# A change to a kernel

A Trainium2 kernel in raw Bass. Each change is traced through the code before it is run; then its result is given, and at the end why.

## The inputs

From the reference program:

~~~python
D_MODEL = 1024
BATCH = 1
SEQ = 256
DEPTH = 1
MLA_HEADS = 8
MLA_Q_RANK = 384
MLA_KV_RANK = 256
MLA_NOPE = 64
MLA_ROPE = 32
MLA_V = 64
ROPE_BASE = 10000.0
DIFF_HEADS = 4
DIFF_D = 64
IN_SPLITS = (MLA_Q_RANK, MLA_KV_RANK, MLA_ROPE,
             2 * DIFF_HEADS * DIFF_D, 2 * DIFF_HEADS * DIFF_D, DIFF_HEADS * 2 * DIFF_D)
IN_WIDTH = sum(IN_SPLITS)
IN_OFFSETS = tuple(int(v) for v in np.cumsum(IN_SPLITS)[:-1])
REL_BUCKETS = 32
REL_MAX_DIST = 128
MEM_LEN = 256
MEM_HEADS = 4
MEM_HEAD_DIM = D_MODEL // MEM_HEADS
D_FF = 2816
Q_BLOCK = 128
ALPHA = (2.0 * DEPTH) ** 0.25
BETA = (8.0 * DEPTH) ** -0.25
LN_EPS = 1e-5
RMS_EPS = 1e-6
DEPTH_2 = 2
HEAD_DIM = 64
N_HEADS = D_MODEL // HEAD_DIM
HEADS_A = (N_HEADS * 3) // 8
HEADS_B = N_HEADS // 4
HEADS_C = N_HEADS - HEADS_A - HEADS_B
D_A = HEADS_A * HEAD_DIM
D_B = HEADS_B * HEAD_DIM
D_C = HEADS_C * HEAD_DIM
D_MIX = D_A + D_B + D_C
D_PROJ = 2 * D_A + 2 * D_B + 3 * D_C
CONV_A_WIDTH = 31
CONV_C_WIDTH = 3
def setup_inputs(seed=0):
    out = dict(first_inputs(seed))
    for name, value in second_inputs(seed + 1).items():
        if name != "x":
            out[name + "_2"] = value
    for name, value in third_inputs(seed + 2).items():
        if name != "x":
            out[name + "_3"] = value
    return out
def setup_inputs(seed=0):
    import zlib
    import numpy as np
    out = dict(_drawn_inputs(seed))
    spreads = {}
    factors = {'q_norm_g': 8.0,
     'kv_norm_g': 8.0,
     'lam_q1': 3.017,
     'lam_k1': 4.56,
     'lam_q2': 2.973,
     'lam_k2': 4.108,
     'diff_norm_g': 3.338,
     'b_gate': 4.084,
     'norm1_g_3': 8.0,
     'q_norm_g_3': 8.0,
     'k_norm_g_3': 8.0,
     'conv_b_3': 8.0,
     'd_skip_3': 200.0,
     'ssd_norm_g_3': 8.0,
     'norm2_g_3': 8.0,
     'w_peer_q_3': 3.755,
     'peer_keys1_3': 3.769,
     'peer_keys2_3': 3.819,
     'peer_u_3': 4.098,
     'peer_v_3': 3.735}
    for name, (base, spread) in spreads.items():
        noise = np.random.default_rng([zlib.crc32(name.encode()), seed]).standard_normal(out[name].shape)
        drawn = base * np.exp(spread * noise) if base else spread * noise
        out[name] = __import__('jax').numpy.asarray(drawn.astype(out[name].dtype))
    for name, factor in factors.items():
        out[name] = (out[name] * factor).astype(out[name].dtype)
    return out
~~~

## The kernel

This version passes the check below. Parts that the changes do not touch are left out, as marked.

~~~python
import math
from contextlib import ExitStack
import numpy as np
import concourse.bass as bass
from concourse import mybir
from concourse.alu_op_type import AluOpType as ALU
F32 = mybir.dt.float32
F32R = mybir.dt.float32r
U32 = mybir.dt.uint32
ACT = mybir.ActivationFunctionType
AX = mybir.AxisListType
P = 128
D = 1024
SEQ = 256
NT = SEQ // P
KD = D // P
# ... lines 17 to 22 left out
HALF = 512
# ... lines 24 to 39 left out
    def __init__(self, kind, slot, tile, cols, ends, split, widths=(), nk=0):
        self.kind, self.slot, self.tile, self.cols, self.split = kind, slot, tile, cols, split
# ... lines 42 to 46 left out
def plan():
    stages = {}
    slot = tile = 0
# ... lines 50 to 52 left out
        slot, tile = slot + len(cols), tile + len(ends)
    def tok(name, nk, widths, split=True):
        s = Stage("tok", 0, 0, [], [], split, nk=nk)
        cols, ends = [], []
        for w in widths:
            kper = s.per_slot(w)
            cols += [min(kper, nk - k) * w for k in range(0, nk, kper)]
            ends.append(len(cols))
        add(name, "tok", cols, ends, split, widths=tuple(widths), nk=nk)
    def rows(name, nk, split=False):
        add(name, "rows", [SLOT] * nk, [nk, nk], split)
    def feat(name, ntile, split=True):
# ... lines 65 to 68 left out
    feat("memk0", 1, False)
    tok("proj", KD, (384, 288, 512))
    feat("qkd", 2)
    tok("qb", Q_RANK // P, (384, 384), False)
    tok("kvb", KV_RANK // P, (512, 512), False)
    tok("gate", KD, (512,) * 4)
# ... lines 75 to 84 stand in the diff
        ffn(f"ffn{2 + 2 * l}")
        feat(f"cina{l}", 2)
        tok(f"bin{l}", KD, (512,))
        feat(f"cinb{l}", 2)
        rows(f"wout{l}", KD)
        ffn(f"ffn{3 + 2 * l}")
    tok("qkv", KD, (512,) * 6)
    tok("gatt", KD, (512, 512))
    tok("z", KD, (512,) * 4)
    tok("atto", KD, (512, 512), False)
    tok("dt", KD, (SSD_H,))
    feat("xbc", 8)
    tok("gssd", KD, (512, 512))
    rows("ssdo", INNER // P, True)
    tok("wo3", KD, (512, 512))
# ... lines 100 to 108 left out
    end = slot
    for i in reversed(range(slot)):
        if not order[i][0]:
            end = i
        run_end[i] = end
    return stages, slot, cols, order, run_end
STAGES, NSLOT, COLS, ORDER, RUN_END = plan()
ROWS = ["ln1", "bgate", "ln2", "ln3", "ln4",
# ... lines 117 to 149 left out
def pack_stream(x):
    out = np.zeros((NSLOT, P, SLOT), np.float32)
    def put_tok(name, w):
        s = STAGES[name]
        slot, c0 = s.slot, 0
        for wd in s.widths:
            kper = s.per_slot(wd)
            blk = w[:, c0:c0 + wd].reshape(s.nk, P, wd)
            for k0 in range(0, s.nk, kper):
                kk = min(kper, s.nk - k0)
                out[slot, :, :kk * wd] = blk[k0:k0 + kk].transpose(1, 0, 2).reshape(P, kk * wd)
                slot += 1
            c0 += wd
# ... lines 163 to 166 left out
    def put_ffn(name, w1, w3, w2):
        s = STAGES[name].slot
        a = w1.reshape(KD, P, NF, P).transpose(2, 1, 0, 3).reshape(NF, P, D)
        b = w3.reshape(KD, P, NF, P).transpose(2, 1, 0, 3).reshape(NF, P, D)
        c = w2.reshape(NF, P, D)
# ... lines 172 to 178 left out
    put_tok("proj", np.concatenate([w[:, :q0], w[:, q0 + 1024:]], axis=1))
    qk = [w[:, q0 + j * 512:q0 + (j + 1) * 512].reshape(D, 8, DIFF_D)[:, QD_ORDER].reshape(D, 512) for j in (0, 1)]
    put_feat("qkd", np.concatenate(qk, axis=1))
    put_tok("gate", x["w_gate"][0])
    put_tok("qb", x["w_q_b"][0])
    put_tok("kvb", x["w_kv_b"][0])
    put_tok("upm", x["w_up_mla"][0])
    put_tok("upd", x["w_up_diff"][0])
# ... lines 187 to 193 stand in the diff
        w = x["w_in_2"][l]
        b0 = 2 * D_A
        c = np.concatenate([w[:, :b0], w[:, b0 + 2 * D_B:]], axis=1)
        put_feat(f"cina{l}", c[:, :D])
        put_feat(f"cinb{l}", c[:, D:])
        put_tok(f"bin{l}", w[:, b0:b0 + 2 * D_B])
        out[STAGES[f"wout{l}"].slot:STAGES[f"wout{l}"].ends[0]] = x["w_out_2"][l].reshape(KD, P, D)[WOUT_K]
    w = x["w_in_3"][0]
    c = 3072
    put_tok("qkv", w[:, :c])
    put_tok("z", w[:, c:c + 2048])
    put_feat("xbc", w[:, c + 2048:c + 6144])
    put_tok("dt", w[:, c + 6144:c + 6176])
    put_tok("gatt", w[:, c + 6176:c + 7200])
    put_tok("gssd", w[:, c + 7200:])
    put_tok("atto", x["w_attn_o_3"][0])
    s = STAGES["ssdo"]
    out[s.slot:s.ends[0]] = x["w_ssd_o_3"][0].reshape(INNER // P, P, D)
    put_tok("wo3", x["w_out_3"][0])
# ... lines 213 to 215 left out
    v = x["peer_v_3"][0].reshape(NKEY, NKEY, D)
# ... lines 217 to 256 left out
def pack_diag(x):
    out = np.zeros((2, P, NDIAG, P), np.float32)
    r = np.arange(P)
    for l in range(2):
        for f in range(3):
            c = slice(f * P, (f + 1) * P)
# ... lines 263 to 267 left out
def shape_constants():
# ... lines 269 to 273 left out
    for t in range(NT):
        dist = (t * P + r)[:, None] - j[None, :]
        c[:, K_MASK + t * SEQ:K_MASK + (t + 1) * SEQ] = np.where(dist >= 0, 0.0, NEG)
        c[:, K_DIST + t * SEQ:K_DIST + (t + 1) * SEQ] = np.where(dist >= 0, dist, -NEG)
# ... lines 278 to 291 left out
def build(nc, wstream, rows, mixrow, cols, diag, consts, relb, keys, x_tok, xT_in, memT_in, ws, out, tbuf):
    ctx = ExitStack()
    with ctx:
# ... lines 295 to 302 left out
        res = sb("res", [P, NT, D])
# ... lines 304 to 312 left out
        psum = ctx.enter_context(nc.psum_tensor("psum", [P, 8, HALF], F32))
# ... lines 314 to 336 left out
        def wait_lin(eng, g):
            if g > 0:
                for t in range(NT):
                    eng.wait_ge(S(f"lin_out{t}"), g)
# ... lines 341 to 345 left out
        def weights(pe, s, turn=0):
            split, o = ORDER[s]
            if split:
                pe.wait_ge(S("w_lo"), o + 1 + LOOP * turn)
                return wpair[:, 0, o % PAIRS], wpair[:, 1, o % PAIRS]
            pe.wait_ge(S(f"loaded{s % RING}"), 16 * (s // RING + 1))
            return (ring[:, s % RING],)
        class Splitter:
# ... lines 354 to 373 left out
            def cover(self, name, n=-1, more=2):
                st = STAGES[name]
                if st.split:
                    end = min(st.ends[n] + more, RUN_END[st.slot])
                    self.to(ORDER[end - 1][1] + 1)
            def begin(self, name, n=3):
                self.to(ORDER[STAGES[name].slot][1] + n)
            def step(self, n=1):
                self.to(self.at + n)
        def products(pe, out_, a, b, start, stop_, signal=None):
            terms = [(0, 0), (0, 1), (1, 0)] if len(a) == 2 else [(0, 0)]
            for n, (i, j) in enumerate(terms):
                last = n == len(terms) - 1
                mm = pe.matmul(out_, a[i], b[j], start=start and n == 0, stop=stop_ and last)
                if last and signal is not None:
                    mm.then_inc(S(signal), 1)
                else:
                    release(mm)
        def part(w, c):
            return [a[:, c] for a in w]
        def bank(g, t):
            return psum[:, 2 * (g % 2) + t, :]
        held = []
        def hold(slot):
            held.append(slot)
# ... lines 399 to 413 left out
        class Count:
            def __init__(self):
                self.at, self.of = 0, {}
            def take(self, name, n):
                self.of[name] = self.at
                self.at += n
                return self.of[name]
        groups = Count()
        QORDER = [("ln1", 4), ("cq", 3), ("q", 4), ("k", 4), ("o", 4), ("mix", 4), ("ln2", 4), ("memo", 4),
# ... lines 423 to 425 left out
        QORDER += [("norm1", 4), ("qk3", 8), ("oa3", 4), ("xs", 8), ("y3", 8), ("mix3", 4), ("norm2", 4),
                   ("peer", 2)]
        for name, n in QORDER:
            groups.take(name, n)
        Q = groups.of
# ... lines 431 to 437 stand in the diff
                if n not in ns:
                    continue
                g = s.tile + n
# ... lines 441 to 446 stand in the diff
                    for k in ks:
                        x_part(pe, k)
                    for t in range(NT):
# ... lines 450 to 460 stand in the diff
            s = STAGES[name]
            kper = s.per_slot(HALF)
            per = s.nk // kper
            n, j = i // per, i % per
            g = s.tile + n
            if j == 0:
                wait_lin(pe, g)
            ws_ = weights(pe, s.slot + i)
            ks = range(j * kper, (j + 1) * kper)
            for t in range(NT):
                for k in ks:
                    end = k == s.nk - 1
                    products(pe, piece_bank(t), src(k, t), part(ws_, slice((k - ks[0]) * HALF, (k - ks[0] + 1) * HALF)),
                             k == 0, end, f"lin_done{t}" if end else None)
# ... lines 475 to 483 stand in the diff
                for t in range(2):
                    for j in range(2):
                        slot = s.slot + 4 * n + 2 * t + j
                        w = weights(pe, slot)
                        for k in range(KD):
                            x_part(pe, k)
                            products(pe, (where or bank)(g, t)[:, j * SEQ:(j + 1) * SEQ],
                                     part(w, slice(k * P, (k + 1) * P)),
                                     [x_[:, k, :] for x_ in src], k == 0, k == KD - 1,
                                     f"lin_done{t}" if j == 1 and k == KD - 1 else None)
                        hold(slot)
                        between(slot + 1 - s.slot)
                    if t == 0 and middle is not None:
                        middle(n)
                if after is not None:
                    after(n)
        def pe_transpose(pe, name, srcs, ready=None, first=0):
            for i, group in enumerate(srcs, first):
# ... lines 502 to 506 left out
                for j, src in enumerate(group):
                    r = src.shape[-1]
                    mm = pe.transpose(psum[0:r, 6 + q % 2, j * P:(j + 1) * P], src, ident)
# ... lines 510 to 512 left out
        def out_transpose(eng, copy, parity, name, n, dst):
            for i in range(n) if isinstance(n, int) else n:
                q = Q[name] + i
                if q % 2 == parity:
                    eng.wait_ge(S("tr_done"), q + 1)
                    to, frm = dst(i, psum[:, 6 + q % 2, :])
                    copy(to, frm).then_inc(S(f"tr_out{parity}"), 1)
        def pairs(src, n=KD):
            return [[src[:, t, c * P:(c + 1) * P] for c in range(c0, min(c0 + 2, n)) for t in range(NT)]
                    for c0 in range(0, n, 2)]
        def into(dst, n=KD):
            def f(i, b):
                m = min(2, n - 2 * i)
                return dst[:, 2 * i:2 * i + m, :], b[:, 0:m * SEQ].rearrange("p (c s) -> p c s", c=m)
# ... lines 527 to 533 left out
        X_ORDER = ["ffn0", "ln1", "o", "mix", "ln2", "memo", "ln3", "n1_0", "mix_0", "n2_0", "n1_1", "mix_1", "n2_1", "norm1",
                   "mix3", "norm2"]
        def quarter(i):
            return slice(4 * (i % 2), 4 * (i % 2) + 4), tt(i // 2)
# ... lines 538 to 726 left out
        def dve_halves(dve, h, src, count):
            dve.tensor_copy(hpair[:, 0, h % 2, :], src).then_inc(S("hid_hi"), 1)
# ... lines 729 to 765 left out
        def dve_peer(dve, split):
# ... lines 767 to 779 left out
            def early_tile(k, i, wi):
# ... lines 781 to 783 left out
                if k < NA:
                    src = ga[:, bass.ds(k + 4 * i, 1), :].rearrange("p o s -> p (o s)")
                else:
                    src = whole(h)
                    g = gb[:, bass.ds(k - NA + 4 * i, 1), :].rearrange("p o s -> p (o s)")
                    dve.tensor_tensor(src, g, weight(k + 4 * i), ALU.mult).then_inc(S("hid_whole"), 1)
# ... lines 790 to 839 left out
        class Rows:
            def __init__(self, dve, chain, stage, scale):
                self.dve, self.chain, self.s, self.scale = dve, chain, STAGES[stage], scale
            def add(self, t, h):
                r = res[:, t, halves(h)]
                self.dve.wait_ge(S(f"lin_done{t}"), self.s.tile + h + 1)
# ... lines 846 to 915 left out
        def act_sqrt(act, name):
            i = NORMS.index(name)
            act.activation(spare, eps_col, ACT.Sqrt)
            for t in range(NT):
                one = slice(t, t + 1)
                if name in LAYER:
                    act.wait_ge(S("norm_ms"), 2 * LAYER.index(name) + t + 1)
                    act.activation(sd[:, one], ms[:, one], ACT.Sqrt).then_inc(S("norm_sd"), 1)
                    continue
                for h in range(2):
# ... lines 926 to 929 left out
                    act.activation(hn[:, t, halves(h)], res[:, t, halves(h)], ACT.Square,
                                   accum_out=ssq[:, t, h:h + 1]).then_inc(S("norm_sq"), 1)
                    act.wait_ge(S("norm_sq"), 4 * RMS.index(name) + 2 * t + h + 1)
                    if h == 0:
                        act.activation(part_ms[:, one], ssq[:, t, 0:1], ACT.Identity, bias=eps_col,
                                       scale=1.0 / D).then_inc(S("norm_part"), 1)
                    else:
                        act.wait_ge(S("norm_part"), 2 * RMS.index(name) + t + 1)
                        act.activation(sd[:, one], ssq[:, t, 1:2], ACT.Sqrt, bias=part_ms[:, one],
                                       scale=1.0 / D).then_inc(S("norm_sd"), 1)
        def pe_norm(pe, name, src):
            for i in range(4):
                pe.wait_ge(S("normed"), 4 * NORMS.index(name) + i + 1)
                q = Q[name] + i
                if i < 2 and q >= 2:
                    pe.wait_ge(S(f"tr_out{q % 2}"), q // 2)
                f, t = quarter(i)
                for j in range(4):
                    c = f.start + j
                    mm = pe.transpose(psum[:, quarter_bank(name, i), j * P:(j + 1) * P],
                                      src[:, i // 2, c * P:(c + 1) * P], ident)
                    if j == 0:
                        release(mm)
                mm.then_inc(S("tr_done"), 1)
        def conv(eng, chain, pad, acc, tiles, upto, taps, w0, b0=None):
            for k in range(upto):
                for f in tiles:
                    w = pcol[:, w0 + f * taps + k:w0 + f * taps + k + 1]
                    src = pad[:, f, k:k + SEQ]
                    if k == 0 and b0 is not None:
                        chain.mark(eng.tensor_scalar(acc[:, f, :], src, w, pcol[:, b0 + f:b0 + f + 1], ALU.mult, ALU.add))
                    elif k == 0:
                        chain.mark(eng.tensor_scalar(acc[:, f, :], src, w, None, ALU.mult))
                    else:
                        chain.wait(len(tiles) - 1)
                        chain.mark(eng.scalar_tensor_tensor(out=acc[:, f, :], in0=src, scalar=w, in1=acc[:, f, :],
# ... lines 966 to 973 left out
                return (i % 2 + 1) if self.causal else NT
        LB, PB, PTB = 18432, 19456, 20480
        def lbuf(i):
            return region(LB, 2, 2, SEQ)[:, i % 2]
        def pbuf(i):
# ... lines 979 to 987 stand in the diff
                        if a.bias is None:
                            pe.wait_ge(S("att_max"), u + i - 1)
                    for e in range(2):
                        h = a.heads(i // 2)[e]
                        w = a.nk(i) * P
                        qk = list(zip(a.qs(h, i % 2), a.ks(h)))
                        for m, (q, k) in enumerate(qk):
                            mm = pe.matmul(psum[:, 4 + i % 2, e * SEQ:e * SEQ + w], q, k[:, 0:w],
                                           start=(m == 0), stop=(m == len(qk) - 1))
                            if e == 0 and m == 0:
                                release(mm)
                    mm.then_inc(S("att_scores"), 1)
                    piece(i)
                j = i - 1
                if 0 <= j < n:
                    pe.wait_ge(S("att_exp"), u + j + 1)
                    if u + j >= 2:
                        pe.wait_ge(S("att_pt"), u + j - 1)
                    for e in range(2):
                        for k in range(a.nk(j)):
                            mm = pe.transpose(psum[:, 6 + j % 2, e * SEQ + k * P:e * SEQ + (k + 1) * P],
                                              pbuf(j)[:, e, k * P:(k + 1) * P], ident)
                    mm.then_inc(S("att_t"), 1)
                j = i - 2
                if 0 <= j < n:
                    pe.wait_ge(S("att_pt"), u + j + 1)
                    if u + j >= 2:
                        pe.wait_ge(S("att_out"), u + j - 1)
                    for e in range(2):
                        h = a.heads(j // 2)[e]
                        for k in range(a.nk(j)):
                            mm = pe.matmul(psum[:, j % 2, e * a.dv:(e + 1) * a.dv],
                                           ptbuf(j)[:, e, k * P:(k + 1) * P], a.vs(h, k),
                                           start=(k == 0), stop=(k == a.nk(j) - 1))
                    mm.then_inc(S("att_pv"), 1)
        def act_attn(act, a, amid=lambda i: None, behind=lambda i: None):
            n, u = a.units, a.u0
            for i in range(n + 1):
                if i < n:
                    w = a.nk(i) * P
                    act.wait_ge(S("att_max"), u + i + 1)
                    if u + i >= 2:
                        act.wait_ge(S("att_t"), u + i - 1)
                    if u + i >= 4:
                        act.wait_ge(S("att_out"), u + i - 3)
                    for e in range(2):
                        src = lbuf(i)[:, e, 0:w] if a.bias is not None else psum[:, 4 + i % 2, e * SEQ:e * SEQ + w]
                        ins = act.activation(pbuf(i)[:, e, 0:w], src, ACT.Exp, bias=nmax[:, i % 4, e:e + 1],
                                             scale=a.scale or 1.0, accum_out=ssum[:, i % 4, e:e + 1])
                    ins.then_inc(S("att_exp"), 1)
                amid(i)
                j = i - 1
                if j >= 0:
                    w = a.nk(j) * P
                    act.wait_ge(S("att_t"), u + j + 1)
                    if u + j >= 2:
                        act.wait_ge(S("att_pv"), u + j - 1)
                    act.copy(ptbuf(j)[:, :, 0:w],
                             psum[:, 6 + j % 2, :].rearrange("p (e k) -> p e k", e=2)[:, :, 0:w]).then_inc(S("att_pt"), 1)
                behind(i)
        def dve_attn(dve, chain, a, put, amid=lambda i: None, behind=lambda i: None):
            n, u = a.units, a.u0
            for i in range(n + 2):
                if i < n:
# ... lines 1052 to 1056 left out
                    if a.bias is None:
                        chain(dve.tensor_reduce(nmax[:, i % 4, :], sc, AX.X, ALU.max))
                        dve.tensor_scalar(nmax[:, i % 4, :], nmax[:, i % 4, :], -a.scale, None,
                                          ALU.mult).then_inc(S("att_max"), 1)
                    else:
                        a.bias(dve, chain, i, sc, lbuf(i)[:, :, 0:w])
                        dve.tensor_reduce(nmax[:, i % 4, :], lbuf(i)[:, :, 0:w], AX.X, ALU.max,
# ... lines 1064 to 1095 left out
        memT = gb[:, 0:8, :]
        mkT = [gb[:, 8:12, :], region(3072, 4, SEQ)]
        mvv = region(4096, NT, 1024)
        mqT = region(6144, KD, SEQ)
        mo = region(8192, NT, 1024)
# ... lines 1101 to 1201 left out
        MEM = Attn("mem", two, 4, False, lambda h, t: [mqT[:, 2 * h + c, tt(t)] for c in range(2)],
# ... lines 1203 to 1208 left out
        def _(sp):
# ... lines 1210 to 1218 left out
            while s < NSLOT:
                end = s
# ... lines 1221 to 1232 left out
            sp.dma_start(out.rearrange("b (t p) d -> p (b t) d", p=P), res[:, :, :]).then_inc(S("stored"), 16)
            sp.wait_ge(S("stored"), 16)
        @block.gpsimd
        def _(pool):
# ... lines 1237 to 1241 left out
            pool.dma_start(res[:, :, :], x_tok.rearrange("b (t p) d -> p (b t) d", p=P)).then_inc(S("x_res"), 16)
# ... lines 1243 to 1255 left out
            pool.dma_start(memT, memT_in).then_inc(S("c_mem"), 16)
# ... lines 1257 to 1260 left out
            for t in range(NT):
                src = bass.AP(tbuf.tensor, 1 + t * P, [[1, P], [512, 8], [1, SEQ]])
                pool.dma_start(dbias[:, t], src).then_inc(S("c_dbias"), 16)
# ... lines 1264 to 1297 left out
        def _(pe):
            X = [xpair[:, a] for a in (0, 1)]
            def xt(k, t):
                return [x_[:, k, tt(t)] for x_ in X]
            def of(b, c0=0):
                return lambda k, t: [b[:, c0 + k, tt(t)]]
# ... lines 1304 to 1310 left out
            def ln1_between(i):
                if i == 1:
                    pe.wait_ge(S("trow"), 1)
                if i == 2:
                    pe_norm(pe, "ln1", res)
            pe_feat(pe, "memk0", [memT], between=ln1_between, where=memk0_bank)
            x_comes("ln1")
            pe_tok(pe, "proj", xt)
# ... lines 1319 to 1325 left out
            pe_feat(pe, "qkd", X, middle=cq_groups)
            pe_transpose(pe, "cq", cqs[2:3], first=2)
            wait_tr(pe, Q["cq"] + 2)
            pe_tok(pe, "qb", of(ctT))
            wait_tr(pe, Q["cq"] + 3)
            pe_tok(pe, "kvb", of(ctT, 3))
            pe.wait_ge(S("roped"), 1)
            for name, src in (("q", qm), ("k", km)):
                pe_transpose(pe, name, [[src[:, t, h, :] for h in (2 * i, 2 * i + 1) for t in range(NT)]
# ... lines 1335 to 1338 left out
            pe_attn(pe, MLA, lambda i: pe_tok_piece(pe, "gate", xt, i))
            pe_attn(pe, DIFF, lambda i: pe_tok_piece(pe, "gate", xt, 8 + i // 2) if i % 2 == 0 else None)
# ... lines 1341 to 1344 left out
            pe_tok(pe, "gate", xt, (3,))
# ... lines 1346 to 1351 left out
            pe_feat(pe, "memk1", [memT], between=o_between)
            wait_tr(pe, Q["o"] + 4)
            pe_tok(pe, "upm", xt)
            pe_tok(pe, "upd", lambda k, t: xt(4 + k, t))
            def mix_between(i):
                if i == 1:
                    pe.wait_ge(S("mixed"), 1)
                    pe_transpose(pe, "mix", pairs(mix)[0:2])
                if i == 2:
                    pe_transpose(pe, "mix", pairs(mix)[2:4], first=2)
# ... lines 1362 to 1372 stand in the diff
            pe_tok(pe, "memo", xt)
            pe_norm(pe, "ln3", res)
            x_comes("ln3")
            pe_ffn(pe, "ffn1")
            for l in range(2):
                pe_norm(pe, f"n1_{l}", hn)
                x_comes(f"n1_{l}")
                pe_ffn(pe, f"ffn{2 + 2 * l}")
                pe_norm(pe, f"mix_{l}", hn)
                x_comes(f"mix_{l}")
                pe_feat(pe, f"cina{l}", X)
                pe_tok(pe, f"bin{l}", xt)
                pe_feat(pe, f"cinb{l}", X)
# ... lines 1386 to 1415 left out
                def wout(js):
                    ws_ = {j: weights(pe, st_out.slot + j)[0] for j in js}
                    for t in range(NT):
                        for n in range(2):
                            for j in js:
                                mm = pe.matmul(bank(st_out.tile + n, t), catT[:, WOUT_K[j], tt(t)],
                                               ws_[j][:, n * HALF:(n + 1) * HALF], start=(j == 0), stop=(j == KD - 1))
                                if j == KD - 1:
                                    mm.then_inc(S(f"lin_done{t}"), 1)
                                else:
                                    release(mm)
                    for j in js:
                        hold(st_out.slot + j)
# ... lines 1429 to 1444 left out
                pe_norm(pe, f"n2_{l}", hn)
                x_comes(f"n2_{l}")
                pe_ffn(pe, f"ffn{3 + 2 * l}")
            pe_norm(pe, "norm1", hn)
            x_comes("norm1")
            pe_tok(pe, "qkv", xt)
            pe_tok(pe, "gatt", xt)
# ... lines 1452 to 1454 left out
            pe_attn(pe, MOBA, lambda i: pe_tok_piece(pe, "z", xt, i))
# ... lines 1456 to 1459 left out
            pe_tok(pe, "atto", of(oaT))
            pe_tok(pe, "dt", xt)
# ... lines 1462 to 1534 left out
            for k in range(16):
# ... lines 1536 to 1538 left out
                if k >= 14:
                    continue
                w = weights(pe, s.slot + k)
                for nn in range(2):
                    for t in range(NT):
                        products(pe, bank(s.tile + nn, t), [xpair[:, a, k % 8, tt(t)] for a in (0, 1)],
                                 part(w, halves(nn)), k == 0, False)
                hold(s.slot + k)
                if k % 2 == 1 and k < 8:
                    y_group(4 + k // 2)
            w = [weights(pe, s.slot + k) for k in (14, 15)]
            for nn in range(2):
                for t in range(NT):
                    for j in range(2):
                        products(pe, bank(s.tile + nn, t), [xpair[:, a, 6 + j, tt(t)] for a in (0, 1)],
                                 part(w[j], halves(nn)), False, j == 1, f"lin_done{t}" if j == 1 else None)
            for k in (14, 15):
                hold(s.slot + k)
            pe_transpose(pe, "mix3", pairs(mix3), ("mix3", 0, 2))
            x_comes("mix3")
            pe_tok(pe, "wo3", xt)
            pe_norm(pe, "norm2", hn)
# ... lines 1561 to 1577 left out
            pe_feat(pe, "pq", X, scores)
# ... lines 1579 to 1602 left out
        def _(act):
# ... lines 1604 to 1606 left out
            def lin(name, t, put, ns=None):
                s = STAGES[name]
                for n in range(s.ntile) if ns is None else ns:
                    split.cover(name, n)
                    act.wait_ge(S(f"lin_done{t}"), s.tile + n + 1)
                    put(n, bank(s.tile + n, t)).then_inc(S(f"lin_out{t}"), 1)
            def tr(name, n, dst):
                out_transpose(act, copy, 0, name, n, dst)
# ... lines 1615 to 1621 left out
            act.wait_ge(S("rel_done"), 1)
            copy(tsb, psum[0:8, 4, :]).then_inc(S("trow"), 1)
            act_sqrt(act, "ln1")
            act_x(act, "ln1")
            split.begin("proj", 2)
            def keys_out(j):
# ... lines 1628 to 1634 stand in the diff
            split.step()
            act.wait_ge(S("c_ms"), 1)
            act.activation(gst[:, 12:16], gst[:, 8:12], ACT.Sqrt).then_inc(S("c_sd"), 1)
            def qkd_out(n, b):
                return copy(qkdT[:, 4 * n:4 * n + 2, :].rearrange("p c s -> p (c s)"), b)
            def cq_out(i, b):
                return (ctT[:, [0, 2, 3][i]:[2, 3, 5][i], :],
                        b[:, 0:[512, 256, 512][i]].rearrange("p (c s) -> p c s", s=SEQ))
            lin("qkd", 0, qkd_out, (0,))
            split.step(2)
            tr("cq", (0, 1), cq_out)
            lin("qkd", 0, qkd_out, (1,))
# ... lines 1647 to 1649 left out
            lin("qb", 0, lambda n, b: copy(qm[:, 0, 4 * n:4 * n + 4, :].rearrange("p h a -> p (h a)"), b[:, 0:384]))
# ... lines 1651 to 1654 left out
            lin("kvb", 0, kv_out)
            split.begin("gate", 2)
            for name, dst in (("q", qT), ("k", kT)):
                tr(name, 4, lambda i, b, dst=dst: (dst[0:96, 2 * i:2 * i + 2, :],
                                                   b[0:96, :].rearrange("p (c s) -> p c s", s=SEQ)))
            act_attn(act, MLA, behind=lambda i: split.step() if i < 8 else None)
            act_attn(act, DIFF, behind=lambda i: split.step() if i < 8 and i % 2 == 0 else None)
            def gate_sigmoid(n):
                act.wait_ge(S("gate_sum"), n + 1)
                c = slice(n * D, (n + 1) * D)
# ... lines 1665 to 1671 left out
            split.begin("upm", 2)
            keys_out(1)
            gate_sigmoid(1)
            split.cover("upm")
            split.cover("upd")
            act_x(act, "mix")
            split.begin("wo", 2)
            values_out(0)
            split.cover("wo")
            act_sqrt(act, "ln2")
# ... lines 1682 to 1689 stand in the diff
            act_x(act, "ln3")
            act_ffn(act, split, "ffn1")
            act_sqrt(act, "ln4")
            for l in range(2):
                act_sqrt(act, f"n1_{l}")
# ... lines 1695 to 1699 left out
                split.cover(f"cina{l}", 0)
                act.wait_ge(S("lin_done0"), s.tile + 1)
                copy(pf[:, 0:2, :].rearrange("p c s -> p (c s)"), bank(s.tile, 0)).then_inc(S("lin_out0"), 1)
                split.cover(f"cina{l}", more=0)
                act.wait_ge(S("lin_done0"), s.tile + 2)
                copy(pf[:, 4:6, :].rearrange("p c s -> p (c s)"), bank(s.tile + 1, 0)).then_inc(S("lin_out0"), 1)
                act.wait_ge(S("lin_out0"), s.tile + 2)
# ... lines 1707 to 1709 left out
                split.cover(f"bin{l}")
                for t in range(NT):
                    act.wait_ge(S(f"lin_done{t}"), s.tile + 1)
                    act.activation(buv[:, t, :], bank(s.tile, t), ACT.Gelu_apprx_tanh).then_inc(S(f"lin_out{t}"), 1)
                act.wait_ge(S("v_ms"), l + 1)
                act.activation(gst[:, 8:10], gst[:, 8:10], ACT.Sqrt).then_inc(S("v_sd"), 1)
                lin(f"cinb{l}", 0, lambda n, b: copy(pf[:, 8 + 4 * n:10 + 4 * n, :].rearrange("p c s -> p (c s)"), b))
# ... lines 1717 to 1723 left out
                split.begin(f"ffn{3 + 2 * l}", 1)
# ... lines 1725 to 1731 left out
            for n in range(s.ntile):
                split.cover("qkv", n)
                c = slice(n * HALF, (n + 1) * HALF)
                act.wait_ge(S("lin_done0"), s.tile + n + 1)
                copy(qkv[:, 0, c], bank(s.tile + n, 0)).then_inc(S("lin_out0"), 1)
# ... lines 1737 to 1740 left out
            def gates(name, ns=(0, 1)):
                s = STAGES[name]
                for n in ns:
                    split.cover(name, n)
                    for t in range(NT):
                        act.wait_ge(S(f"lin_done{t}"), s.tile + n + 1)
                        if t == 1 and n == 0:
                            act.wait_ge(S("lin_out1"), s.tile)
                        act.activation(g3[:, t, n * HALF:(n + 1) * HALF], bank(s.tile + n, t),
# ... lines 1750 to 1756 left out
            def z_out(i):
                n = i // 4
                if i % 4 == 3:
                    act.wait_ge(S("lin_done0"), sz.tile + n + 1)
                    if n == 0:
                        act.wait_ge(S("lin_out0"), sz.tile)
                    copy(zz(0, n, 14336), piece_bank(0)).then_inc(S("lin_out0"), 1)
# ... lines 1764 to 1766 left out
            act_attn(act, MOBA, z_out, z_split)
            tr("oa3", 4, into(oaT))
            split.begin("dt")
# ... lines 1770 to 1772 left out
            split.cover("dt")
# ... lines 1774 to 1779 left out
            for n in range(s.ntile + 1):
# ... lines 1781 to 1784 left out
                    act.wait_ge(S("lin_done0"), s.tile + n + 1)
# ... lines 1786 to 1793 left out
                if m >= 0:
                    act.wait_ge(S("conv3"), m + 1)
                    dst = cvb[:, m % 2] if m < 4 else (bT if m < 6 else cT)[:, 4 * (m % 2):4 * (m % 2) + 4, :]
                    act.activation(dst, cvb[:, m % 2], ACT.Silu).then_inc(S("silu3"), 1)
# ... lines 1798 to 1833 left out
            split.cover("ssdo", more=1)
            split.begin("wo3")
            act_x(act, "mix3")
            split.cover("wo3", more=1)
# ... lines 1838 to 1840 left out
            for n in range(5):
                if n < 4:
                    split.cover("pq", n)
                    act.wait_ge(S("lin_done0"), s.tile + n + 1)
                    copy(pqT[:, 4 * n:4 * n + 2, :].rearrange("p c s -> p (c s)"), bank(s.tile + n, 0))\
# ... lines 1846 to 1866 left out
            def onehot(n):
# ... lines 1868 to 1870 left out
                tok = n * 4 + 3
                act.activation(ohd, iota, ACT.Abs, bias=selT[:, 1, tok:tok + 1], scale=-1.0).then_inc(S("oh_dist"), 1)
# ... lines 1873 to 1891 left out
        def _(dve):
# ... lines 1893 to 1895 left out
            def lin(name, t, put, ns=None):
                s = STAGES[name]
                for n in range(s.ntile) if ns is None else ns:
                    split.cover(name, n)
                    dve.wait_ge(S(f"lin_done{t}"), s.tile + n + 1)
                    put(n, bank(s.tile + n, t)).then_inc(S(f"lin_out{t}"), 1)
            def tr(name, n, dst):
                out_transpose(dve, copy, 1, name, n, dst)
# ... lines 1904 to 1914 left out
            rows = Rows(dve, chain, "ffn0", 0.5 / ALPHA)
            dve_layer(dve, rows, "ln1", LN_EPS / ALPHA ** 2, True)
            rows.row_used("ln1")
            dve_x(dve, "ln1")
            split.begin("proj", 2)
            def keys_out(j):
# ... lines 1921 to 1927 stand in the diff
            wait_lin(dve, STAGES["proj"].tile + 3)
            for t in range(NT):
                chain.mark(dve.bn_stats(bst[:, t, 0:6], cq[:, t, :]))
                chain.mark(dve.bn_stats(bst[:, t, 6:12], ckv[:, t, 0:256]))
            chain.wait()
# ... lines 1933 to 1957 left out
            lin("qkd", 1, qkd_out, (0,))
            split.step(2)
            tr("cq", (0, 1), cq_out)
            lin("qkd", 1, qkd_out, (1,))
            rt = rtmp.rearrange("p h a -> p (h a)")
            for j in range(2):
                chain(dve.tensor_tensor(rt[:, 0:64], mixp[:, 768 + 128 * j:832 + 128 * j],
                                        mixp[:, 832 + 128 * j:896 + 128 * j], ALU.mult))
                chain(dve.tensor_reduce(lam[:, j:j + 1], rt[:, 0:64], AX.X, ALU.add))
# ... lines 1967 to 1980 left out
            lin("qb", 1, lambda n, b: copy(qm[:, 1, 4 * n:4 * n + 4, :].rearrange("p h a -> p (h a)"), b[:, 0:384]))
# ... lines 1982 to 1989 left out
            lin("kvb", 1, kv_out)
            wait_lin(dve, STAGES["kvb"].tile + 2)
            dve.nop().then_inc(S("roped"), 1)
            split.begin("gate", 2)
            wait_row(dve, "bgate")
            def gate_out(n, b):
                g = STAGES["gate"].tile + n
                c = slice(n * HALF, (n + 1) * HALF)
                for t in range(NT):
                    dve.wait_ge(S(f"lin_done{t}"), g + 1)
# ... lines 2000 to 2003 left out
            for name, dst in (("q", qT), ("k", kT)):
                tr(name, 4, lambda i, b, dst=dst: (dst[0:96, 2 * i:2 * i + 2, :],
# ... lines 2006 to 2014 left out
            dve_attn(dve, chain, MLA, lambda j, o: scaled(
                j, o, om[:, j % 2, 128 * (j // 2):128 * (j // 2) + 128].rearrange("p (e d) -> p e d", e=2), 64),
                lambda i: gate_out(i // 4, piece_bank) if i % 4 == 3 and i < 8 else None,
# ... lines 2018 to 2025 left out
            dve_attn(dve, chain, DIFF, put_diff, lambda i: gate_out(2, piece_bank) if i == 6 else None,
# ... lines 2027 to 2031 left out
            for t in range(NT):
                chain.mark(dve.tensor_reduce(gst[:, 4 * t:4 * t + 4], mix[:, t, 0:512].rearrange("p (h d) -> p h d", h=4),
                                             AX.X, ALU.add))
# ... lines 2035 to 2047 left out
            gate_out(3, lambda t: bank(STAGES["gate"].tile + 3, t))
            dve.nop().then_inc(S("row_used"), 1)
            dve_x(dve, "o")
            split.begin("upm", 2)
            keys_out(1)
            for name in ("upm", "upd"):
                s = STAGES[name]
                dve.wait_ge(S("gate_ready"), 1 + (name == "upd"))
                for n in range(2):
                    split.cover(name, n)
                    for t in range(NT):
                        c = slice(n * HALF, (n + 1) * HALF)
                        dve.wait_ge(S(f"lin_done{t}"), s.tile + n + 1)
                        if name == "upm":
                            dve.tensor_tensor(mix[:, t, c], bank(s.tile + n, t), gate[:, t, c], ALU.mult)\
                               .then_inc(S(f"lin_out{t}"), 1)
                        else:
                            g = gate[:, t, D + n * HALF:D + (n + 1) * HALF]
                            dve.tensor_tensor(g, bank(s.tile + n, t), g, ALU.mult).then_inc(S(f"lin_out{t}"), 1)
# ... lines 2067 to 2070 left out
            split.begin("wo", 2)
            values_out(0)
            split.cover("wo")
            rows = Rows(dve, chain, "wo", 1.0 / ALPHA)
            dve_layer(dve, rows, "ln2", LN_EPS / ALPHA ** 2, False)
            rows.row_used("ln2")
# ... lines 2077 to 2086 stand in the diff
            dve_layer(dve, rows, "ln3", LN_EPS / ALPHA ** 2, False)
            rows.row_used("ln3")
            dve.nop().then_inc(S("ws_free"), 1)
            dve_x(dve, "ln3")
            dve_ffn(dve, split, "ffn1")
            rows = Rows(dve, chain, "ffn1", 0.5 / ALPHA)
# ... lines 2093 to 2117 left out
            for l in range(2):
# ... lines 2119 to 2126 left out
                split.cover(f"cina{l}", 0)
                dve.wait_ge(S("lin_done1"), s.tile + 1)
                copy(pf[:, 2:4, :].rearrange("p c s -> p (c s)"), bank(s.tile, 1)).then_inc(S("lin_out1"), 1)
                split.cover(f"cina{l}", more=0)
                dve.wait_ge(S("lin_out0"), s.tile + 1)
# ... lines 2132 to 2140 left out
                def layer_stats(src, cols, sig):
                    for t in range(NT):
                        chain.mark(dve.bn_stats(bst[:, t, 0:6], src(t)))
# ... lines 2144 to 2149 left out
                def layer_rows(src, out_, g, b, cols, sig):
                    dve.wait_ge(S(sig), l + 1)
                    chain.mark(dve.reciprocal(grs[:, cols], gst[:, cols]))
                    for t in range(NT):
                        chain.mark(dve.scalar_tensor_tensor(out=out_[:, t, :], in0=src(t), scalar=mv[:, t, 0:1],
# ... lines 2155 to 2165 left out
                copy(pf[:, 6:8, :].rearrange("p c s -> p (c s)"), bank(s.tile + 1, 1)).then_inc(S("lin_out1"), 1)
# ... lines 2167 to 2172 left out
                layer_stats(lambda t: buv[:, t, 256:512], slice(8, 10), "v_ms")
                split.step()
                layer_rows(lambda t: buv[:, t, 256:512], vtok, lnab[:, 768:1024], lnab[:, 1024:1280], slice(8, 10), "v_sd")
# ... lines 2176 to 2181 left out
                copy(pf[:, 10:12, :].rearrange("p c s -> p (c s)"), bank(s.tile, 1)).then_inc(S("lin_out1"), 1)
# ... lines 2183 to 2186 left out
                copy(pf[:, 14:16, :].rearrange("p c s -> p (c s)"), bank(s.tile + 1, 1)).then_inc(S("lin_out1"), 1)
# ... lines 2188 to 2251 left out
            for n in range(s.ntile):
                split.cover("qkv", n)
                dve.wait_ge(S("lin_done1"), s.tile + n + 1)
                copy(qkv[:, 1, n * HALF:(n + 1) * HALF], bank(s.tile + n, 1)).then_inc(S("lin_out1"), 1)
# ... lines 2256 to 2294 left out
            def z_out(i):
                n = i // 4
                if i % 4 == 3:
# ... lines 2298 to 2300 left out
                    copy(zz(1, n, 14336), piece_bank(1)).then_inc(S("lin_out1"), 1)
# ... lines 2302 to 2308 left out
            for n in range(2):
                for t in range(NT):
                    c = slice(n * HALF, (n + 1) * HALF)
                    dve.wait_ge(S(f"lin_done{t}"), s.tile + n + 1)
# ... lines 2313 to 2318 left out
            for t in range(NT):
                dve.wait_ge(S(f"lin_done{t}"), s.tile + 1)
# ... lines 2321 to 2357 left out
            for n in range(s.ntile):
# ... lines 2359 to 2368 left out
                for k in range(1, SSD_CONV):
                    for f in range(4):
# ... lines 2371 to 2376 left out
                        src, acc = cbuf[:, n % 2, f, k:k + SEQ], cvb[:, n % 2, f, :]
# ... lines 2378 to 2461 left out
            for n in range(2):
                for t in range(NT):
                    c = slice(n * HALF, (n + 1) * HALF)
                    dve.wait_ge(S(f"lin_done{t}"), s.tile + n + 1)
# ... lines 2466 to 2493 left out
            end = ORDER[s.slot + s.nslot - 1][1] + 1
# ... lines 2495 to 2573 left out
            def onehots(n):
                if n >= 2:
                    dve.wait_ge(S("w_done"), n - 1)
                for j in range(4):
                    tok = slice(n * 4 + j, n * 4 + j + 1)
# ... lines 2579 to 2607 left out
def kernel(**inputs):
# ... lines 2609 to 2629 left out
    tbuf = nc.dram_tensor("tbuf", (P, 8, 512), F32, kind="Internal").ap()
# ... lines 2631 to 2634 left out
~~~

## The check

Each version is built for the chip and then run in the instruction-level simulator with its race detector on. The run must end, and the outputs must be finite and agree with the reference within bounds. A version can fail by a data race, a semaphore race, a deadlock, NaN or inf, wrong values, a read of memory that it has not written, or a refusal by the build. The simulator fills memory that was never written with NaN and refuses most reads of bytes that still belong to an earlier tile.

## Change 1, to the kernel above

~~~diff
--- before.py
+++ after.py
@@ -75,10 +75,12 @@
     feat("memk1", 1, False)
     tok("upm", 4, (512, 512))
     tok("upd", 4, (512, 512))
-    tok("memv0", KD, (512,), False)
+    tok("memv0", KD, (256,), False)
     tok("wo", KD, (512, 512))
-    tok("memv1", KD, (512,), False)
+    tok("memv1", KD, (256,), False)
     feat("memq", 2)
+    tok("memv2", KD, (256,), False)
+    tok("memv3", KD, (256,), False)
     tok("memo", KD, (512, 512))
     ffn("ffn1")
     for l in range(2):
@@ -187,7 +189,8 @@
     put_tok("wo", x["w_o"][0])
     for j in range(2):
         put_feat(f"memk{j}", x["mem_w_kv"][0][:, j * HALF:(j + 1) * HALF])
-        put_tok(f"memv{j}", x["mem_w_kv"][0][:, D + j * HALF:D + (j + 1) * HALF])
+    for j in range(4):
+        put_tok(f"memv{j}", x["mem_w_kv"][0][:, D + j * SEQ:D + (j + 1) * SEQ])
     put_feat("memq", x["mem_w_q"][0])
     put_tok("memo", x["mem_w_o"][0])
     for l in range(2):
@@ -431,7 +434,7 @@
         U0 = {"mla": 0, "diff": 8, "mem": 16, "moba": 20}
         FT0 = {f"ffn{i}": i * NF for i in range(6)}
         FT0["peer"] = 6 * NF
-        def pe_tok(pe, name, src, ns=range(8), between=lambda i: None):
+        def pe_tok(pe, name, src, ns=range(8), between=lambda i: None, where=None):
             s = STAGES[name]
             slot = ([s.slot] + s.ends)[ns[0]]
             for n, w in enumerate(s.widths):
@@ -441,6 +444,7 @@
                 kper = s.per_slot(w)
                 if g >= 2:
                     wait_lin(pe, g - 1)
+                dst = where or (lambda t: bank(g, t)[:, 0:w])
                 for k0 in range(0, s.nk, kper):
                     ks = range(k0, min(k0 + kper, s.nk))
                     ws_ = weights(pe, slot)
@@ -450,11 +454,13 @@
                         for k in ks:
                             rhs = part(ws_, slice((k - k0) * w, (k - k0 + 1) * w))
                             end = k == s.nk - 1
-                            products(pe, bank(g, t)[:, 0:w], src(k, t), rhs, k == 0, end,
+                            products(pe, dst(t), src(k, t), rhs, k == 0, end,
                                      f"lin_done{t}" if end else None)
                     hold(slot)
                     slot += 1
                     between(slot - s.slot)
+        def late_values(j):
+            return lambda t: psum[:, 2 + t, (j - 2) * SEQ:(j - 1) * SEQ]
         def memk0_bank(g, t):
             return psum[:, 5 - t, :]
         def pe_tok_piece(pe, name, src, i):
@@ -475,9 +481,20 @@
             hold(s.slot + i)
         def piece_bank(t):
             return psum[:, 2 + t, :]
-        def pe_feat(pe, name, src, after=None, middle=None, between=lambda i: None, where=None):
+        def pe_feat_slot(pe, name, i, src):
+            s = STAGES[name]
+            w = weights(pe, s.slot + i)
+            t, j = i % 4 // 2, i % 2
+            for k in range(KD):
+                products(pe, piece_bank(t)[:, j * SEQ:(j + 1) * SEQ], part(w, slice(k * P, (k + 1) * P)),
+                         [x_[:, k, :] for x_ in src], k == 0, k == KD - 1,
+                         f"lin_done{t}" if j == 1 and k == KD - 1 else None)
+            hold(s.slot + i)
+        def pe_feat(pe, name, src, after=None, middle=None, between=lambda i: None, where=None, ns=range(8)):
             s = STAGES[name]
             for n in range(s.ntile):
+                if n not in ns:
+                    continue
                 g = s.tile + n
                 if g >= 2 and where is None:
                     wait_lin(pe, g - 1)
@@ -979,9 +996,10 @@
             return region(PB, 2, 2, SEQ)[:, i % 2]
         def ptbuf(i):
             return region(PTB, 2, 2, SEQ)[:, i % 2]
-        def pe_attn(pe, a, piece=lambda i: None):
+        def pe_attn(pe, a, piece=lambda i: None, before=lambda i: None):
             n, u = a.units, a.u0
             for i in range(n + 2):
+                before(i)
                 if i < n:
                     if u + i >= 2:
                         pe.wait_ge(S("att_exp" if a.bias is None else "att_max"), u + i - 1)
@@ -1362,11 +1380,24 @@
             pe_tok(pe, "memv0", of(memT), between=mix_between)
             x_comes("mix")
             pe_tok(pe, "wo", xt)
-            pe_tok(pe, "memv1", of(memT), between=lambda i: pe_norm(pe, "ln2", res) if i == 2 else None)
+            pe_tok(pe, "memv1", of(memT), between=lambda i: pe_norm(pe, "ln2", res) if i == 1 else None)
             x_comes("ln2")
-            pe_feat(pe, "memq", X)
-            wait_lin(pe, STAGES["memo"].tile)
-            pe_attn(pe, MEM)
+            pe_feat(pe, "memq", X, ns=(0,))
+            sq = STAGES["memq"]
+            def mem_before(i):
+                if i in (0, 2):
+                    wait_lin(pe, sq.tile + 1 + i // 2)
+                if i == 3:
+                    wait_lin(pe, STAGES["memv3"].tile)
+                if i == 4:
+                    wait_lin(pe, STAGES["memo"].tile)
+            def mem_piece(i):
+                if i < 2:
+                    for j in range(2):
+                        pe_feat_slot(pe, "memq", 4 + 2 * i + j, X)
+                else:
+                    pe_tok(pe, f"memv{i}", of(memT), where=late_values(i))
+            pe_attn(pe, MEM, mem_piece, mem_before)
             pe.wait_ge(S("mo_ready"), 1)
             pe_transpose(pe, "memo", pairs(mo))
             x_comes("memo")
@@ -1628,7 +1659,8 @@
                 lin(f"memk{j}", 0, lambda n, b: copy(mkT[j][:, 0:2, :].rearrange("p c s -> p (c s)"),
                                                      b if j else memk0_bank(0, 0)))
             def values_out(j):
-                lin(f"memv{j}", 0, lambda n, b: copy(mvv[:, 0, j * HALF:(j + 1) * HALF], b))
+                lin(f"memv{j}", 0, lambda n, b: copy(mvv[:, 0, j * SEQ:(j + 1) * SEQ],
+                                                     b[:, 0:SEQ] if j < 2 else late_values(j)(0)))
             keys_out(0)
             lin("proj", 0, lambda n, b: copy([cq[:, 0, :], ckv[:, 0, :], vd[:, 0].rearrange("p h d -> p (h d)")][n],
                                              b[:, 0:STAGES["proj"].widths[n]]))
@@ -1682,8 +1714,19 @@
             act_x(act, "ln2")
             split.begin("memq", 2)
             values_out(1)
-            lin("memq", 0, lambda n, b: copy(mqT[:, 4 * n:4 * n + 2, :].rearrange("p c s -> p (c s)"), b))
-            act_attn(act, MEM)
+            def queries_out(n):
+                lin("memq", 0, lambda n, b: copy(mqT[:, 4 * n:4 * n + 2, :].rearrange("p c s -> p (c s)"),
+                                                 b if n == 0 else piece_bank(0)), (n,))
+            def mem_amid(i):
+                if i == 0:
+                    split.cover("memq", 1)
+                if i == 1:
+                    queries_out(1)
+                if i in (2, 3):
+                    values_out(i)
+            queries_out(0)
+            act_attn(act, MEM, mem_amid)
+            split.begin("memo", 2)
             act_x(act, "memo")
             split.cover("memo", more=1)
             act_sqrt(act, "ln3")
@@ -1921,7 +1964,8 @@
                 lin(f"memk{j}", 1, lambda n, b: copy(mkT[j][:, 2:4, :].rearrange("p c s -> p (c s)"),
                                                      b if j else memk0_bank(0, 1)))
             def values_out(j):
-                lin(f"memv{j}", 1, lambda n, b: copy(mvv[:, 1, j * HALF:(j + 1) * HALF], b))
+                lin(f"memv{j}", 1, lambda n, b: copy(mvv[:, 1, j * SEQ:(j + 1) * SEQ],
+                                                     b[:, 0:SEQ] if j < 2 else late_values(j)(1)))
             keys_out(0)
             lin("proj", 1, lambda n, b: copy([cq[:, 1, :], ckv[:, 1, :], vd[:, 1].rearrange("p h d -> p (h d)")][n],
                                              b[:, 0:STAGES["proj"].widths[n]]))
@@ -2077,10 +2121,22 @@
             dve_x(dve, "ln2")
             split.begin("memq", 2)
             values_out(1)
-            lin("memq", 1, lambda n, b: copy(mqT[:, 4 * n + 2:4 * n + 4, :].rearrange("p c s -> p (c s)"), b))
+            def queries_out(n):
+                lin("memq", 1, lambda n, b: copy(mqT[:, 4 * n + 2:4 * n + 4, :].rearrange("p c s -> p (c s)"),
+                                                 b if n == 0 else piece_bank(1)), (n,))
+            def mem_amid(i):
+                if i == 0:
+                    split.cover("memq", 1)
+                if i == 1:
+                    queries_out(1)
+                if i in (2, 3):
+                    values_out(i)
+            queries_out(0)
             dve_attn(dve, chain, MEM, lambda j, o: scaled(
-                j, o, mo[:, j % 2, 512 * (j // 2):512 * (j // 2) + 512].rearrange("p (e d) -> p e d", e=2), 256))
+                j, o, mo[:, j % 2, 512 * (j // 2):512 * (j // 2) + 512].rearrange("p (e d) -> p e d", e=2), 256),
+                mem_amid)
             dve.nop().then_inc(S("mo_ready"), 1)
+            split.begin("memo", 2)
             dve_x(dve, "memo")
             split.cover("memo", more=1)
             rows = Rows(dve, chain, "memo", 1.0 / ALPHA)
~~~

### Trace

1. Hunks in order.
- plan: `memv0`, `memv1` narrow to 256 columns; `memv2`, `memv3` added after `memq`. Tile and slot numbers shift.
- pack: four `memv{j}` of 256 columns each.
- `pe_tok`: optional `where` for the PSUM destination.
- `late_values(j)`: `psum[:, 2 + t, (j - 2) * SEQ:(j - 1) * SEQ]`, banks 2 and 3.
- `pe_feat_slot`: one `memq` slot into `piece_bank(t)`; `pe_feat` gains `ns`.
- `pe_attn`: a `before(i)` hook.
- PE: `ln2` hook at `i == 1`; `memq` tile 1, `memv2`, `memv3` move inside MEM attention; `wait_lin(pe, STAGES["memo"].tile)` becomes `mem_before`.
- ACT and DVE: `values_out` at 256 columns, `queries_out`, `mem_amid`, `split.begin("memo", 2)`. Semaphores: `lin_done{t}`, `lin_out{t}`, `att_*`, `w_lo`.

2. Tile numbers. Let T = `memq.tile`. Then memv1 = T-1, memq = T and T+1, memv2 = T+2, memv3 = T+3, memo = T+4. From the printed stages: proj 3, qkd 2, qb 2, kvb 2, gate 4, memk1 1, upm 2, upd 2, memv0 1, wo 2, memv1 1 add to 22, plus memk0 1 and ffn0. ffn0 is read through `Rows` with two halves, so 2 tiles, giving T = 25; the `ffn` plan lines are left out. An odd T puts tile T in banks 2, 3. Two tiles are added, so later parities hold.

3. Slots. `ws_` is `[P, SLOT]` and `rows` stores a 1024-wide row per slot, so a 512-wide stage held 2 k per slot, 4 slots. At 256 wide it is 4 k per slot, 2 slots, and `between` fires with 1 and 2. `mix_between` needs `i == 1` and `i == 2`: both still fire. The `ln2` hook at `i == 1` fires once. `put_tok` uses the same `per_slot`, and `D + j * SEQ` for j = 0..3 covers the 1024 value columns. PE consumes slots in plan order: memq 0..3, 4..7, memv2, memv3, memo.

4. MEM attention has `u0` = 16 and 4 units. The output view `512 * (j // 2)` with e = 2 and d = 256 means units 0, 1 use heads 0, 1 (mqT chunks 0..3, mvv columns 0..511) and units 2, 3 use heads 2, 3. Banks: scores 4, 5; transposes 6, 7; PV `psum[:, j % 2]`, 0 and 1; pieces 2, 3.

5. PE by trip.
- i=0: `wait_lin(T+1)`, scores 0, slots 4, 5 into bank 2, `lin_done0` = T+2.
- i=1: scores 1, slots 6, 7 into bank 3, `lin_done1` = T+2; transposes 0.
- i=2: `wait_lin(T+2)`, scores 2, memv2 (inner `wait_lin(g - 1)` = T+1) into columns 0:256 of banks 2, 3, `lin_done` = T+3; transposes 1; PV 0.
- i=3: `wait_lin(T+3)`, scores 3, memv3 into columns 256:512, `lin_done` = T+4; transposes 2; PV 1.
- i=4: `wait_lin(T+4)`, transposes 3, PV 2. i=5: PV 3.

6. Are banks 2, 3 written while read? `lin_out{t}` reaching g means tiles below g are copied out. Slots 4..7 follow `wait_lin(T+1)`, which covers tile T and memv1 whichever parity holds. memv2 overwrites tile T+1's bank after `wait_lin(pe, sq.tile + 1 + i // 2)` at i=2. memv3 writes other columns of the bank that `values_out(2)` reads; the Trainium skill, "PSUM — Partial Sum Buffer", warns that disjoint columns of one bank still collide. `wait_lin(pe, STAGES["memv3"].tile)` = T+3 puts that copy first. memo's first tile T+4 lands in banks 2, 3 for odd T, after `wait_lin(T+4)` at i=4.

7. Banks 0, 1. PV 0 at i=2 writes bank 0 after `wait_lin(T+2)`, so memv1's copy from it is finished. memo's writes into banks 0, 1 come after `pe.wait_ge(S("mo_ready"), 1)`, as before.

8. Accumulation bits. That page states that a start matmul clears the bits of its whole bank. Could a group open in bank 2 lose them? memv2 spans two slots: bank 2 k 0..3, bank 3 k 0..3, then k 4..7 on each. No other start reaches either bank between them. In `pe_feat_slot`, j=0 finishes at `k == KD - 1` before j=1 starts; the data of columns 0:256 stays. `start=start and n == 0` limits the clear to the first term. The `dst` lambda is rebuilt each n with the current g and w.

9. SBUF readers. Scores 0, 1 read mqT 0..3, written by `queries_out(0)` on ACT (0:2) and DVE (2:4), covered by `wait_lin(T+1)`. Scores 2 read chunks 4..7, written by `queries_out(1)`, covered by T+2. PV 0, 1 read mvv 0:512 from tiles T-4 and T-1. PV 2 reads 512:1024 for both t after T+4. Each byte has a writer before its first read.

10. Semaphore order. `lin_out0` is raised only by ACT here and `lin_out1` only by DVE, in the order T-1, T, T+1, T+2, T+3, one each. Waits `s.tile + n + 1` = T+2, T+3, T+4 match step 5. `lin_done` increments ride on matmuls, which "TensorE: Matmul & The Clock Gate" says complete in program order. The new copies have no read-after-write with their ACT or DVE neighbours.

11. Deadlock, ACT side. The order is exp(i), `amid(i)`, copy of transposes i-1. amid(1) waits `lin_done0` T+2, raised at PE i=0. amid(2) waits T+3, raised at PE i=2 after waits on `lin_out` T+2 and `att_exp`, `att_max` 17, all earlier. exp(2) waits `att_t` 17 (PE i=1) and `att_out` 15. PV 0 waits `att_pt` 17 from ACT i=1. PE i=3 needs `values_out(2)`, done in ACT i=2. exp(3) waits `att_t` 18 (PE i=2); amid(3) waits memv3, which precedes transposes 2. PV 1 waits `att_pt` 18, ACT i=2, after amid(2), already met. PE i=4 needs amid(3), which depends only on earlier PE work. No cycle.

12. Deadlock, DVE side. The place of `amid` in `dve_attn` and the output step are left out. The printed loop begins with max(i), and the passing `gate_out(..., piece_bank)` is hooked the same way. With max(i), amid(i), output i-2: amid(1) needs PE i=1's piece, which follows scores 1. amid(2) needs memv2, issued before PV 0. amid(3) needs memv3, issued before PV 1. PE i=3 needs amid(2), which waits only on PE i=2. If output precedes amid, out(0) waits PV 0 in PE i=2, still before PE's i=3 wait. Both orders close.

13. Split weights. Slots 4..7 need `w_lo`. `queries_out(0)` covers `ends[0] + 2` = 6 slots, enough for slots 4, 5 at PE i=0. `split.cover("memq", 1)` at amid(0) splits 6 and 7, capped by `RUN_END` at the unsplit memv2. Splitting 6, 7 needs pair buffers freed by earlier memq slots, all consumed before or in PE i=0. `release`, `Splitter.to` and PAIRS are left out. Every new piece begins after scores, whose first matmul calls `release(mm)`. `split.begin("memo", 2)` follows attention, when all memq pairs are long consumed.

14. Weighing. No fault shows in the printed lines. The riskiest new access is memv3's matmul into banks 2, 3 beside the copies of memv2, closed by `wait_lin(pe, STAGES["memv3"].tile)`. Next is PV 2's read of mvv, closed by the wait at `i == 4`. The remaining doubt is a stall in the unprinted splitter or slot release. The forecast is a pass.

Verdict before the run: it passes the check (chance of passing: 80 in 100).

### Result

The version passed the check. It also gave the right result on a Trainium2 chip.

## Why change 1 passed

A near version failed with a data race:

~~~text
PsumBankConflict: PSUM bank conflict (core 0): PE WRITE(psum) and the earlier Activation READ(psum) both use PSUM bank 2, partitions 0-31, and nothing orders them: the earlier instruction is Activation instruction #262 and engine PE is only synchronized with Activation instructions through #259.
Prior Instruction I-14651 : ACT TensorCopy wait:S[lin_done0]>=28 out=[dt.float32@arena_set+4608:[[32768, 128], [1, 256]]] in=[dt.float32@psum_set+1024:[[4096, 128], [1, 256]]]  update:S[lin_out0]++1
[cut]
~~~

From that version to this one:

~~~diff
--- before.py
+++ after.py
@@ -1388,4 +1388,6 @@
                 if i in (0, 2):
                     wait_lin(pe, sq.tile + 1 + i // 2)
+                if i == 3:
+                    wait_lin(pe, STAGES["memv3"].tile)
                 if i == 4:
                     wait_lin(pe, STAGES["memo"].tile)
~~~

The weakest place is PSUM banks 2 and 3, which `late_values` shares between `memv2` (columns 0:256) and `memv3` (256:512). `pe_tok`'s own `wait_lin(pe, g - 1)` suits alternating banks. For `memv3` (tile 28) it waits for `lin_out` 27, which covers `memq` tile 26 but not the copy of `memv2`. The line `wait_lin(pe, STAGES["memv3"].tile)` at `i == 3` waits for 28 and places both `values_out(2)` copies first.

The near version lacks that line. Its I-14651 is ACT's `values_out(2)`:
- It waits `lin_done0>=28`, which is tile 27 plus 1.
- It reads `psum_set+1024`, which is bank 2.
- It writes `arena_set+4608`, which is `mvv` at 4096 plus 512.

The PE instruction is cut from the message; it is likely `memv3`'s first matmul into bank 2. PE's sync through #259 likely is the `att_pt` copy of trip 1, with two Exp activations between it and #262.

The rule comes from the Trainium skill, "PSUM — Partial Sum Buffer": two engines on one bank and quadrant collide even at disjoint columns, raising an error and corrupting reads. The message agrees with it. DVE's copy from bank 3 has the same exposure (not shown in the message). The near version on a chip: not run.

The trace in hindsight. Step 6 decided it: it named `memv3`'s write beside `values_out(2)` and closed it with `wait_lin(pe, STAGES["memv3"].tile)`, the very line the near version lacks. Step 2 inferred two tiles for `ffn0` from its reading through `Rows`, with the `ffn` plan lines unprinted; `lin_done0>=28` in the message confirms T = 25. Step 3 inferred SLOT = 1024. Step 12 rested on the left-out part of `dve_attn`. Step 13 rested on the unprinted `release`, `Splitter.to` and PAIRS, and its claim about freed pair buffers was a guess. The completed simulator run and the correct chip result settle the doubt about a splitter or slot stall for these inputs.

To carry over. When a matmul stage is redirected from alternating banks into a fixed PSUM bank, recompute what the helper's built-in wait covers. Check that a wait orders the write after the copy of that bank's previous user, even where the columns differ.
